# A change to a kernel

A Trainium2 kernel in Tile. Each change is traced through the code before it is run; then its result is given, and at the end why.

## The inputs

From the reference program:

~~~python
D_MODEL = 2048
BATCH = 1
SEQ = 256
DEPTH = 1
D_MIX = D_MODEL
D_SSM = D_MIX // 2
D_ATTN = D_MIX - D_SSM
HEAD_DIM = 64
N_HEADS = D_ATTN // HEAD_DIM
SSM_GROUP = 16
N_SSM_GROUPS = D_SSM // SSM_GROUP
SSM_STATE = 64
DILATIONS = ((128, 1), (512, 4), (2048, 16))
D_FF = ((8 * D_MODEL // 3 + 127) // 128) * 128
DT_MIN = 0.001
DT_MAX = 0.1
EPS = 1e-6
NEG_INF = -1e30
_first_inputs = first_inputs
_narrow_inputs = first_inputs
GRID_W = 64
CTX_LEN = 256
NH_A = 8
DK_A = 128
DV_A = 256
QK_A = NH_A * DK_A
V_A = NH_A * DV_A
CONV_W = 3
CHUNK = 64
M_INIT = -1e30
NH_B = 16
NKV_B = 4
HD_B = 128
Q_B = NH_B * HD_B
KV_B = NKV_B * HD_B
ROT_HALF = HD_B // 2
ROPE_THETA = 10000.0
Q_BLOCK = 128
ALPHA = (2 * DEPTH) ** 0.25
BETA = (8 * DEPTH) ** -0.25
KV_WIDTHS = (2 * QK_A, V_A, 4 * NH_A, KV_B, KV_B)
N_KV = 2 * QK_A + V_A + 4 * NH_A + 2 * KV_B
OUT_WIDTHS = (V_A, V_A, Q_B, Q_B, 2 * D_MODEL)
N_IN = N_KV + 2 * V_A + 2 * Q_B + 2 * D_MODEL
_drawn_inputs = setup_inputs
def setup_inputs(seed=0):
    out = dict(first_inputs(seed))
    for name, value in second_inputs(seed + 1).items():
        if name != "x":
            out[name + "_2"] = value
    return out
def setup_inputs(seed=0):
    import zlib
    import numpy as np
    out = dict(_drawn_inputs(seed))
    spreads = {}
    factors = {}
    for name, (base, spread) in spreads.items():
        noise = np.random.default_rng([zlib.crc32(name.encode()), seed]).standard_normal(out[name].shape)
        drawn = base * np.exp(spread * noise) if base else spread * noise
        out[name] = __import__('jax').numpy.asarray(drawn.astype(out[name].dtype))
    for name, factor in factors.items():
        out[name] = (out[name] * factor).astype(out[name].dtype)
    return out
~~~

## The kernel

This version passes the check below. Parts that the changes do not touch are left out, as marked.

~~~python
import math
from itertools import chain
import numpy as np
from concourse import mybir
import concourse.bass as bass
import concourse.tile as tile
F32 = mybir.dt.float32
F32R = mybir.dt.float32r
I32 = mybir.dt.int32
AF = mybir.ActivationFunctionType
OP = mybir.AluOpType
AX = mybir.AxisListType
PSUM = bass.MemoryType.PSUM
DRAM = bass.MemoryType.DRAM
P = 128
D = 2048
T = 256
FF = 5504
EPS = 1e-6
class Nul:
    def __getattr__(self, name):
        return self
    def __call__(self, *a, **k):
        return self
    def __getitem__(self, i):
        return self
    def __enter__(self):
        return self
    def __exit__(self, *a):
        return False
class Parts(tuple):
    pass
class Stream:
    RAW = 3
    HI = 4
    LO = 3
    def __init__(self, K, plan):
        self.K, self.plan = K, plan
        self.off, at = {}, {}
        for key in plan or []:
            if key not in self.off:
                name, k0, nk, n0, w = key
                self.off[key] = at.get(name, 0)
                at[name] = at.get(name, 0) + P * nk * w
        self.units = []
        for p, (name, k0, nk, n0, w) in enumerate(plan or []):
            for u in range(0, nk, 2):
                self.units.append((p, u, min(2, nk - u), w))
        self.asked, self.cur = [], 0
        self.nd = self.nh = self.ns = 0
        self.raw, self.parts = {}, {}
    def ask(self, key):
        if self.plan is None:
            self.asked.append(key)
        else:
            assert self.plan[len(self.asked)] == key, (key, self.plan[len(self.asked)])
            self.asked.append(key)
    def load(self, upto):
        K = self.K
        while self.nd < min(upto, len(self.plan)):
            key = self.plan[self.nd]
            name, k0, nk, n0, w = key
            r = K.raw.tile([P, 2048], F32, tag="raw", name="raw")
            src = K.a["w_" + name]
            ap = bass.AP(tensor=src.tensor, offset=src.offset + self.off[key], ap=[[nk * w, P], [1, nk * w]])
            K.nc.sync.dma_start(r[:, :nk * w], ap)
            self.raw[self.nd] = r
            self.nd += 1
    def round(self, upto):
        K = self.K
        while self.nh < min(upto, len(self.units)):
            p, u, nu, w = self.units[self.nh]
            if u == 0:
                self.load(p + self.RAW)
                self.raw.pop(p - 2, None)
            raw = self.raw[p][:, u * w:u * w + nu * w]
            hi = K.wpool.tile([P, 1024], F32R, tag="whi", name="whi", bufs=self.HI + 1)
            K.nc.scalar.activation(hi[:, :nu * w], raw, AF.Copy)
            self.parts[self.nh] = hi, raw, nu * w
            self.nh += 1
    def split(self, upto):
        K = self.K
        while self.ns < min(upto, len(self.units)):
            hi, raw, n = self.parts[self.ns]
            lo = K.wpool.tile([P, 1024], F32R, tag="wlo", name="wlo", bufs=self.LO + 1)
            K.nc.vector.tensor_sub(lo[:, :n], raw, hi[:, :n].bitcast(F32))
            self.parts[self.ns] = hi, lo
            self.ns += 1
    def unit(self):
        if self.plan is None:
            return Nul(), Nul()
        i = self.cur
        self.cur += 1
        self.round(i + 1 + min(self.HI, i + 1))
        self.split(i + 1 + min(self.LO, i + 1))
        return self.parts.pop(i)
class Core:
    def __init__(self, nc, tc, a, plan):
        self.nc, self.tc, self.a = nc, tc, a
        self.dry = plan is None
        self.stream = Stream(self, plan)
        self.now = 0
        self.later = []
        self.side = []
        self.load = 0.0
        self.share = 1350.0
    def pools(self, ctx):
        tp = lambda **k: ctx.enter_context(self.tc.tile_pool(**k))
        self.raw = tp(name="raw", bufs=Stream.RAW)
        self.wpool = tp(name="wpool", bufs=1)
        self.big = tp(name="big", bufs=10)
        self.mid = tp(name="mid", bufs=10)
        self.con = tp(name="con", bufs=1)
        self.sm = tp(name="sm", bufs=4)
        self.accp = tp(name="accp", bufs=2, space=PSUM)
        self.tps = tp(name="tps", bufs=4, space=PSUM)
        self.dram = tp(name="scr", bufs=1, space=DRAM)
    def b8(self, name, shape=(P, 2048), dt=F32):
        return self.big.tile(list(shape), dt, tag="b8", name=name)
    def m4(self, name, shape=(P, 1024), dt=F32):
        return self.mid.tile(list(shape), dt, tag="m4", name=name)
    def t1(self, name, shape=(P, 256), dt=F32):
        return self.sm.tile(list(shape), dt, tag="t1", name=name, bufs=6)
    def t2(self, name, shape=(P, 514), dt=F32):
        return self.sm.tile(list(shape), dt, tag="t2", name=name, bufs=3)
    def s(self, name, shape, dt=F32, bufs=4):
        return self.sm.tile(list(shape), dt, tag=name, name=name, bufs=bufs)
    def c(self, name, shape, dt=F32):
        return self.con.tile(list(shape), dt, tag=name, name=name)
    def ps(self, name="tp", shape=(P, 512)):
        return self.tps.tile(list(shape), F32, tag="tp", name=name)
    def defer(self, ticks, fn):
        self.later.append([self.now + ticks, fn])
    def spawn(self, gen, first=False):
        task = [self.now, gen, False]
        self.side.insert(0 if first else len(self.side), task)
        return task
    def step(self, task):
        try:
            r = next(task[1])
        except StopIteration:
            task[2] = True
            self.side.remove(task)
            return 0.0
        cost, lag = r if isinstance(r, tuple) else (r, 0)
        task[0] = self.now + lag
        return cost
    def tick(self):
        self.now += 1
        due = [l for l in self.later if l[0] <= self.now]
        self.later = [l for l in self.later if l[0] > self.now]
        for _, fn in due:
            fn()
        self.load = max(0.0, self.load - self.share)
        for task in list(self.side):
            while not task[2] and task[0] <= self.now and self.load < self.share:
                self.load += self.step(task)
    def flush(self):
        while self.later:
            l = min(self.later, key=lambda l: l[0])
            self.later.remove(l)
            l[1]()
    def finish(self, *tasks):
        while not all(task[2] for task in tasks):
            self.now += 1
            for task in tasks:
                if not task[2]:
                    self.step(task)
    def gemm(self, form, name, kts, n0, w, xT, evac, early=False):
        nc = self.nc
        acc = self.accp.tile([P, 2, 512], F32, tag="acc", name="acc")
        i, nK = 0, len(kts)
        while i < nK:
            ks = kts[i:i + (2 if early and i < 4 else 4)]
            self.stream.ask((name, ks[0], len(ks), n0, w))
            for u0 in range(0, len(ks), 2):
                hi, lo = self.stream.unit()
                for j in range(min(2, len(ks) - u0)):
                    xh, xl = xT[ks[u0 + j]]
                    first, last = i == 0, i == nK - 1
                    wh, wl = hi[:, j * w:(j + 1) * w], lo[:, j * w:(j + 1) * w]
                    if form == "B":
                        for t in range(2):
                            ts = slice(t * 128, t * 128 + 128)
                            o = acc[:, t, :w]
                            nc.tensor.matmul(o, xh[:, ts], wh, start=first, stop=False)
                            nc.tensor.matmul(o, xh[:, ts], wl, start=False, stop=False)
                            nc.tensor.matmul(o, xl[:, ts], wh, start=False, stop=last)
                    else:
                        for n in range(w // 128):
                            ns = slice(n * 128, n * 128 + 128)
                            o = acc[:, n // 2, n % 2 * 256:n % 2 * 256 + 256]
                            sk = dict(skip_group_check=True)
                            nc.tensor.matmul(o, wh[:, ns], xh, start=first and n % 2 == 0, stop=False, **sk)
                            nc.tensor.matmul(o, wh[:, ns], xl, start=False, stop=False, **sk)
                            nc.tensor.matmul(o, wl[:, ns], xh, start=False, stop=last, **sk)
                    i += 1
                self.tick()
        evac(acc)
    def new_xT(self, n=16, name="xT"):
        out = {}
        for k0 in range(0, n, 8):
            h = self.b8(name + "h", (P, 8, 256), F32R)
            l = self.b8(name + "l", (P, 8, 256), F32R)
            for k in range(min(8, n - k0)):
                out[k0 + k] = Parts((h[:, k, :], l[:, k, :]))
                out[k0 + k].two = tuple(z[:, k:min(k + 2, 8), :] for z in (h, l))
        return out
    def to_xT(self, src, kts, xT, gain=None):
        nc = self.nc
        for i in range(0, len(kts), 2):
            pair = kts[i:i + 2]
            p = self.ps("tr")
            for j, kt in enumerate(pair):
                for t in range(2):
                    o = j * 256 + t * 128
                    nc.tensor.transpose(p[:, o:o + 128], src(kt, t), self.ident[:])
            if gain is None and len(pair) == 2:
                hi, lo = xT[pair[0]].two
                p3 = p[:].rearrange("p (a b) -> p a b", a=2)
                nc.scalar.activation(hi, p3, AF.Copy)
                nc.vector.tensor_sub(lo, p3, hi.bitcast(F32))
                continue
            pj = lambda j: p[:, j * 256:j * 256 + 256]
            for j, kt in enumerate(pair):
                nc.scalar.activation(xT[kt][0], pj(j), AF.Copy, scale=gain(kt) if gain else 1.0)
            for j, kt in enumerate(pair):
                hi, lo = xT[kt]
                if gain is None:
                    nc.vector.tensor_sub(lo, pj(j), hi.bitcast(F32))
                else:
                    nc.vector.scalar_tensor_tensor(lo, pj(j), gain(kt), hi.bitcast(F32), op0=OP.mult, op1=OP.subtract)
    def rsqrt(self, x, shape, name):
        v = self.nc.vector
        i = self.s(name + "i", shape, I32)
        y = self.s(name + "y", shape)
        t = self.s(name + "t", shape)
        v.tensor_scalar(i[:], x.bitcast(I32), 1, None, op0=OP.logical_shift_right)
        v.tensor_scalar(y[:].bitcast(I32), i[:], -1.0, float(0x5f3759df), op0=OP.mult, op1=OP.add)
        for _ in range(3):
            v.tensor_mul(t[:], y[:], y[:])
            v.scalar_tensor_tensor(t[:], t[:], -0.5, x, op0=OP.mult, op1=OP.mult)
            v.scalar_tensor_tensor(y[:], t[:], 1.5, y[:], op0=OP.add, op1=OP.mult)
        return y
def chunks(total, w=512):
    return [(n, min(w, total - n)) for n in range(0, total, w)]
class Norm:
    def __init__(self, K, name, n):
        self.K, self.name = K, name
        self.ss = K.s(name + "ss", (P, 2, n), bufs=1)
    def add(self, t, i, x):
        j = self.K.m4("junk", (P, 512))
        self.K.nc.scalar.activation(j[:], x, AF.Square, accum_out=self.ss[:, t, i:i + 1])
    def mean(self, width):
        K, v = self.K, self.K.nc.vector
        m = K.s(self.name + "ms", (P, 2), bufs=1)
        v.tensor_reduce(m[:], self.ss[:], axis=AX.X, op=OP.add)
        v.tensor_scalar(m[:], m[:], 1.0 / width, EPS, op0=OP.mult, op1=OP.add)
        return m
    def done(self, width):
        K, m = self.K, self.mean(width)
        return K.rsqrt(m[:], (P, 2), self.name + "r")
def ffn(K, w, xT, rstd, h, finished, before_last=None):
# ... lines 264 to 267 left out
    kx = list(range(16))
    G = {}
    def gate_up(b):
        start, width = blocks[b]
        G[b] = K.new_xT(8, "gT")
        for c0, cw in chunks(width):
# ... lines 274 to 276 left out
            def ev_gate(acc):
                for t in range(2):
                    nc.scalar.activation(sg[:, t, :cw], acc[:, t, :cw], AF.Silu, scale=rstd()[:, t:t + 1])
            def ev_up(acc):
                for t in range(2):
                    nc.vector.scalar_tensor_tensor(g[:, t, :cw], acc[:, t, :cw], rstd()[:, t:t + 1], sg[:, t, :cw],
                                                   op0=OP.mult, op1=OP.mult)
            K.gemm("B", w + "_w_gate", kx, n0, cw, xT, ev_gate, early=w == "ffn1" and n0 == 0)
            K.gemm("B", w + "_w_up", kx, n0, cw, xT, ev_up)
            ks = [c0 // 128 + k for k in range(cw // 128)]
            def turn(g=g, ks=ks, c0=c0, Gb=G[b]):
                K.to_xT(lambda kt, t: g[:, t, kt * 128 - c0:kt * 128 - c0 + 128], ks, Gb)
            K.defer(2, turn)
    def down(b):
        k0, nk = blocks[b][0] // 128, blocks[b][1] // 128
        for i, (n0, nw) in enumerate(chunks(D)):
            def ev(acc):
                for t in range(2):
                    o = h[t][:, n0:n0 + nw]
                    nc.vector.scalar_tensor_tensor(o, acc[:, t, :nw], 0.5, o, op0=OP.mult, op1=OP.add)
                if b == nb - 1:
                    finished(i)
            K.gemm("B", w + "_w_down", [k0 + k for k in range(nk)], n0, nw, {k0 + k: G[b][k] for k in range(nk)}, ev)
# ... lines 300 to 306 left out
MAGIC = 12582912.0
# ... lines 308 to 310 left out
TWO_PI = 6.283185307179586
# ... lines 312 to 328 left out
def ssm_prep(K):
# ... lines 330 to 341 left out
    K.mag = K.c("mag", sh)
    K.turn = K.c("turn", sh)
# ... lines 344 to 376 left out
    o = K.dram.tile([2, P, 32, 32], F32, name="cfold")
    K.cfold = o
# ... lines 379 to 391 left out
    K.steps = K.t1("steps")
    nc.gpsimd.dma_start(K.steps[:], a["steps"])
    K.rot = K.dram.tile([16, P, 1024], F32, name="rot")
# ... lines 395 to 414 left out
def mod_vectors(K):
    nc = K.nc
    K.cs = K.c("cs", (P, 2, 16))
    nc.gpsimd.dma_start(K.cs[:, 0], K.a["c_x"])
    nc.gpsimd.dma_start(K.cs[:, 1], K.a["c_ctx"])
    yield 0, 4
    nc.scalar.activation(K.cs[:], K.cs[:], AF.Silu)
    K.modT = K.c("modT", (P, 2, 2, 16))
    K.gate = K.dram.tile([1, D], F32, name="gate")
# ... lines 424 to 434 left out
            def fetch(kt):
                if kt < 16:
                    raws[kt] = K.m4("mraw")
                    nc.sync.dma_start(raws[kt][:], a["w_mod"][kt * 128:kt * 128 + 128, n0:n0 + 1024])
# ... lines 439 to 468 left out
def layer_stats(K, x, name):
    v = K.nc.vector
    st = K.s(name + "st", (P, 4, 6), bufs=2)
    mv = K.s(name + "mv", (P, 2), bufs=2)
    e = K.s(name + "e", (P, 1), bufs=2)
    for q in range(4):
        v.bn_stats(st[:, q], x[:, q * 512:q * 512 + 512])
    v.bn_aggr(mv[:], st[:].rearrange("p a b -> p (a b)"))
    v.tensor_scalar(e[:], mv[:, 1:2], EPS, None, op0=OP.add)
    return mv, K.rsqrt(e[:], (P, 1), name + "q")
def ctx_norm(K):
    nc, v = K.nc, K.nc.vector
    K.cnorm = K.dram.tile([2, P, D], F32, name="cnorm")
    for t in range(2):
        x = K.b8("ctx")
        nc.gpsimd.dma_start(x[:], K.a["ctx"][t * 128:t * 128 + 128, :])
        yield 0, 3
        mv, r = layer_stats(K, x, "cn")
        yield 3500
        v.tensor_scalar(x[:], x[:], mv[:, 0:1], r[:], op0=OP.subtract, op1=OP.mult)
        nc.gpsimd.dma_start(K.cnorm[t], x[:])
        yield 1200
def token_row(K, r, name):
    nc = K.nc
    p = K.ps("row")
    for t in range(2):
        nc.tensor.transpose(p[:, t * 128:t * 128 + 128], r[:, t:t + 1].to_broadcast([P, P]), K.ident[:])
    row = K.s(name, (P, 256), bufs=1)
    nc.vector.tensor_copy(row[:], p[:, :256])
    return row
class TokenSquares:
    def __init__(self, K, name):
        self.K, self.name = K, name
        self.sum = None
    def add(self, x):
        K = self.K
        sq = K.t1("sq")
        K.nc.scalar.activation(sq[:], x, AF.Square)
        if self.sum is None:
            self.sum = sq
        else:
            K.nc.gpsimd.tensor_add(self.sum[:], self.sum[:], sq[:])
    def done(self, width):
        K, nc = self.K, self.K.nc
        p = K.ps("ssp")
        for t in range(2):
            nc.tensor.matmul(p[:, t:t + 1], self.sum[:, t * 128:t * 128 + 128], K.ones[:, 0:1], start=True, stop=True)
        m = K.s(self.name + "ms", (P, 2), bufs=1)
        nc.vector.tensor_scalar(m[:], p[:, 0:2], 1.0 / width, EPS, op0=OP.mult, op1=OP.add)
        return K.rsqrt(m[:], (P, 2), self.name + "r")
def ssm_states(K, uT):
    nc, v, a = K.nc, K.nc.vector, K.a
    B, C, E = {}, {}, {}
    def fetch(jp):
        if jp >= 16:
            return
        if jp % 2 == 0:
            kt = jp // 2
            B[kt] = K.t1("sB", (P, 2, 128))
            nc.gpsimd.dma_start(B[kt][:], a["s_b"][kt])
            C[kt] = K.t1("sC", (P, 2, 4, 32))
            for i in range(2):
                nc.gpsimd.dma_start(C[kt][:, i], K.cfold[i, :, 4 * kt:4 * kt + 4, :])
        E[jp] = K.m4("rot", (P, 2, 2, 256))
        nc.gpsimd.dma_start(E[jp][:].rearrange("p a b c -> p (a b c)"), K.rot[jp])
    def out(jp, re, im):
        kt, half = divmod(jp, 2)
        p = K.ps("sy")
        for ri, s in enumerate((re, im)):
            for j in range(2):
                q = 32 * (2 * half + j)
                nc.tensor.matmul(p[q:q + 32, :256], C[kt][:, ri, 2 * half + j], s[:, j], start=ri == 0, stop=ri == 1,
                                 skip_group_check=True)
        q = slice(64 * half, 64 * half + 64)
        v.scalar_tensor_tensor(uT[q, kt, :], uT[q, kt, :], K.ssd[q, kt:kt + 1], p[q, :256], op0=OP.mult, op1=OP.add)
# ... lines 544 to 586 left out
def ssm_gelu(K, uT, yT):
    nc, v = K.nc, K.nc.vector
    yT.update(K.new_xT(8, "yT"))
    for k in range(8):
        nc.scalar.activation(uT[:, k], uT[:, k], AF.Gelu_apprx_tanh)
        nc.scalar.activation(yT[k][0], uT[:, k], AF.Copy)
        v.tensor_sub(yT[k][1], uT[:, k], yT[k][0].bitcast(F32))
        if k % 2:
            yield 700
def attend1(K, qT, kT, vt, mix, sq):
    nc, v = K.nc, K.nc.vector
    COLS = (slice(0, 128), slice(128, 384))
    S, PT = {}, {}
    def products(kt):
        ps = [K.ps("ap") for e in range(2)]
        for t in range(2):
            for e in range(2):
                r = slice(64 * e, 64 * e + 64)
                nc.tensor.matmul(ps[e][:, COLS[t]], qT[r, kt, t * 128:t * 128 + 128], kT[r, kt, :128 * (t + 1)],
                                 start=t == 0, stop=True, skip_group_check=True)
        return ps
    def scores(kt, e, p):
# ... lines 609 to 619 left out
        yield 450
    def turn(kt):
        s = S.pop(kt)
        PT[kt] = K.m4("aPT", (P, 2, 384))
        for e in range(2):
            p = K.ps("apt")
            for i in range(3):
                o = slice(i * 128, i * 128 + 128)
                nc.tensor.transpose(p[:, o], s[:, e, o], K.ident[:])
            nc.scalar.activation(PT[kt][:, e], p[:, :384], AF.Copy)
# ... lines 630 to 641 left out
        hi, lo = mix[kt]
# ... lines 643 to 646 left out
    for kt in range(10):
# ... lines 648 to 656 left out
        if 0 <= kt - 1 < 8:
            turn(kt - 1)
            yield 0, 0 if kt < 7 else 2
def conv(K, acc, kts, y, scale):
    nc, v = K.nc, K.nc.vector
    for n, kt in enumerate(kts):
# ... lines 663 to 670 left out
        v.tensor_scalar(y, y, scale, None, op0=OP.mult)
    yield 700
DK = 128.0 ** -0.5
def ctx_columns(K, xT):
    nc, v = K.nc, K.nc.vector
    kx = list(range(16))
    K.ck = K.dram.tile([2, P, 1024], F32, name="ck")
    K.cv = K.dram.tile([2, P, 2048], F32, name="cv")
    K.cb = K.dram.tile([2, P, 1056], F32, name="cb")
    tasks = []
    for i in range(2):
        def after(acc, i=i):
            y = K.m4("cky", (P, 4, 256))
            yield from conv(K, acc, [8 + 4 * i + n for n in range(4)], y[:], DK)
            yield 0, 2
            z = K.m4("ckt", (P, 2, 512))
            for t in range(2):
                p = K.ps("ckp")
                for n in range(4):
                    nc.tensor.transpose(p[:, n * 128:n * 128 + 128], y[:, n, t * 128:t * 128 + 128], K.ident[:])
                nc.scalar.activation(z[:, t], p[:], AF.Copy)
                nc.gpsimd.dma_start(K.ck[t, :, i * 512:i * 512 + 512], z[:, t])
                yield 300
        def ev(acc):
            tasks.append(K.spawn(after(acc), first=True))
        K.gemm("T", "w_in_2", kx, 1024 + 512 * i, 512, xT, ev)
    def keep(dst, n0, w):
        def ev(acc):
            z = K.m4("ckeep", (P, 2, 512))
            nc.scalar.activation(z[:, :, :w], acc[:, :, :w], AF.Copy)
            for t in range(2):
                nc.gpsimd.dma_start(dst[t, :, n0:n0 + w], z[:, t, :w])
        return ev
    for n0 in range(0, 2048, 512):
        K.gemm("B", "w_in_2", kx, 2048 + n0, 512, xT, keep(K.cv, n0, 512))
    for n0, w in ((0, 288), (288, 256)):
        K.gemm("B", "w_in_2", kx, 4096 + n0, w, xT, keep(K.cb, n0, w))
    K.finish(*tasks)
def ctx_values(K, xT):
    nc = K.nc
    def ev(acc):
        z = K.m4("ckeep", (P, 2, 512))
        nc.scalar.activation(z[:], acc[:], AF.Copy)
        for t in range(2):
            nc.gpsimd.dma_start(K.cb[t, :, 544:1056], z[:, t])
    K.gemm("B", "w_in_2", list(range(16)), 4096 + 544, 512, xT, ev)
def ctx_again(K, xT):
    nc, v = K.nc, K.nc.vector
    for q in range(4):
        x = K.m4("ca", (P, 4, 256))
        nc.sync.dma_start(x[:], K.cuT[:, 4 * q:4 * q + 4, :])
        if q % 2 == 0:
            xT.update({4 * q + k: z for k, z in K.new_xT(8, "cT").items()})
        yield 0, 2
        for k in range(4):
            hi, lo = xT[4 * q + k]
            nc.scalar.activation(hi, x[:, k], AF.Copy)
            v.tensor_sub(lo, x[:, k], hi.bitcast(F32))
        yield 1300
def next_norm(K, h, gain, name, xT, R, spill=None):
    N = Norm(K, name, 4)
    def fin(i):
        c = slice(i * 512, i * 512 + 512)
        for t in range(2):
            N.add(t, i, h[t][:, c])
            if spill is not None:
                K.nc.gpsimd.dma_start(spill[t, :, c], h[t][:, c])
        if i == 0:
            xT.update(K.new_xT())
        src = lambda kt, t: h[t][:, kt * 128:kt * 128 + 128]
        K.defer(2, lambda: K.to_xT(src, [4 * i + q for q in range(4)], xT, gain=gain))
        if i == 3:
            R[name] = N.done(D)
    return fin
def constants(K):
    nc, a = K.nc, K.a
    K.ident = K.c("ident", (P, P))
    nc.sync.dma_start(K.ident[:], a["ident"])
    g = K.c("gains", (P, 3, 16))
    nc.gpsimd.dma_start(g[:], a["gains"])
    K.gain = lambda i: (lambda kt: g[:, i, kt:kt + 1])
def constants1(K):
    nc, a = K.nc, K.a
    yield 0, 6
    for name, shape in (("ones", (P, 1)), ("mask1", (P, 384)), ("halfpi", (P, 1)), ("ssd", (P, 8)), ("glub", (P, 8)),
                        ("gain_ssm", (P, 8)), ("gain_attn", (P, 8)), ("convw", (P, 4, 16))):
        t = K.c(name, shape)
        nc.gpsimd.dma_start(t[:], a[name])
        setattr(K, name, t)
def block1(K):
    nc, v, a = K.nc, K.nc.vector, K.a
    kx = list(range(16))
    h = [K.b8(f"h{t}") for t in range(2)]
    constants(K)
    for n in range(4):
        for t in range(2):
            c = slice(n * 512, n * 512 + 512)
            nc.sync.dma_start(h[t][:, c], a["x"][t * 128:t * 128 + 128, c])
        if n < 3 and not K.dry:
            K.stream.load((2, 3, 3)[n])
    xT = K.new_xT()
    N = Norm(K, "n1", 4)
    src = lambda kt, t: h[t][:, kt * 128:kt * 128 + 128]
    R = {}
    for n in range(4):
        turn = lambda n=n: K.to_xT(src, [4 * n + i for i in range(4)], xT, gain=K.gain(0))
        if n:
            K.defer(2 * n - 1, turn)
        else:
            turn()
        for t in range(2):
            K.defer(2 * n + 1, lambda n=n, t=t: N.add(t, n, h[t][:, n * 512:n * 512 + 512]))
    K.defer(8, lambda: R.update(n1=N.done(D)))
    K.share = 1060.0
    early = [K.spawn(chain(constants1(K), mod_vectors(K), ctx_norm(K), ssm_prep(K), mod_rows(K, (0, 1), (0, 1))))]
    K.hspill = K.dram.tile([2, P, D], F32, name="hspill")
    xT2 = {}
    ffn(K, "ffn1", xT, lambda: R["n1"], h, next_norm(K, h, K.gain(1), "n2", xT2, R, K.hspill))
    K.finish(*early)
    K.share = 1600.0
    r2 = R["n2"]
    K.defer(5, lambda: R.update(rb=token_row(K, r2, "rb")))
    uT, qT, kT = (K.b8(n, (P, 8, 256)) for n in ("uT", "qT", "kT"))
    vt = K.b8("vt", (P, 2, 1024))
    def keepT(dst, i):
        def ev(acc):
            for q in range(2):
                o = dst[:, 4 * i + 2 * q:4 * i + 2 * q + 2, :]
                v.tensor_tensor(o, acc[:, q].rearrange("p (a b) -> p a b", a=2), R["rb"][:, None, :].to_broadcast([P, 2, 256]),
                                op=OP.mult)
        return ev
    for dst, n0 in ((uT, 3072), (qT, 0), (kT, 1024)):
        for i in range(2):
            K.gemm("T", "w_in", kx, n0 + 512 * i, 512, xT2, keepT(dst, i))
        if dst is uT:
            ssm = K.spawn(ssm_states(K, uT))
    cT = {}
    K.cuT = K.dram.tile([P, 16, 256], F32, name="cuT")
    def ctx_load(z):
        x = K.m4("cu", (P, 2, 512))
        for t in range(2):
            nc.gpsimd.dma_start(x[:, t], K.cnorm[t, :, z * 512:z * 512 + 512])
        return x
    def ctx_turn(x, k0):
        p = K.ps("tr")
        for j in range(2):
            for t in range(2):
                o = j * 256 + t * 128
                nc.tensor.transpose(p[:, o:o + 128], x[:, t, (k0 % 4 + j) * 128:(k0 % 4 + j) * 128 + 128], K.ident[:])
        x2 = affine(K, p, k0, 1, cT)
        nc.gpsimd.dma_start(K.cuT[:, k0:k0 + 2, :], x2[:])
    def ctx_half(q, x):
        cT.update({8 * q + k: z for k, z in K.new_xT(8, "cT").items()})
        for z in range(2):
            for k in range(2):
                k0 = 8 * q + 4 * z + 2 * k
                K.defer(2 * z + k, lambda y=x[z], k0=k0: ctx_turn(y, k0))
    for i in range(2):
        def ev(acc):
            for t in range(2):
                nc.scalar.activation(vt[:, t, i * 512:i * 512 + 512], acc[:, t], AF.Copy, scale=r2[:, t:t + 1])
# ... lines 832 to 848 left out
    def add_to_h(rr, n0):
        def ev(acc):
            for t in range(2):
                o = h[t][:, n0:n0 + 512]
                v.scalar_tensor_tensor(o, acc[:, t], rr[:, t:t + 1], o, op0=OP.mult, op1=OP.add)
        return ev
    shift = {8 + k: x for k, x in mixA.items()}
    def attn_half(chunk):
        K.gemm("B", "w_out", [8 + k for k in range(8)], 512 * chunk, 512, shift, add_to_h(rA, 512 * chunk))
# ... lines 858 to 880 left out
        def ev(acc):
            tasks.append(K.spawn(glu_out(acc, i), first=True))
# ... lines 883 to 889 left out
    for i, n0 in enumerate(range(0, D, 512)):
        def ev(acc):
            add_to_h(rS, n0)(acc)
            fin(i)
        K.gemm("B", "w_out", list(range(8)), n0, 512, mixS, ev)
    return h, xT3, R
def affine(K, p, kt, row, dst):
    hi, lo = dst[kt].two
    x = K.t2("aff", (P, 2, 256))
    for j in range(2):
        scale, shift = (K.modT[:, row, i, kt + j:kt + j + 1] for i in (1, 0))
        K.nc.scalar.activation(x[:, j], p[:, j * 256:j * 256 + 256], AF.Identity, scale=scale, bias=shift)
    K.nc.vector.tensor_copy(hi, x[:])
    K.nc.vector.tensor_sub(lo, x[:], hi.bitcast(F32))
    return x
NQ, NV, NIF, NOA, NZA, NQB, NZB, NGA, NGB = 0, 2048, 4096, 5152, 7200, 9248, 11296, 13344, 15392
ALPHA = 2.0 ** 0.25
# ... lines 907 to 954 left out
    K.gr = b, a, M
    yield 3500
def rows_to_cols(K, rows, name):
    nc = K.nc
    out = K.s(name, (P, 2, 2, 8), bufs=1)
    p = K.ps("rc")
    for t in range(2):
        for d in range(2):
            o = (t * 2 + d) * 8
            nc.tensor.transpose(p[:, o:o + 8], rows[:, d, t * 128:t * 128 + 128], K.ident[0:8, 0:8])
    nc.vector.tensor_copy(out[:].rearrange("p t d h -> p (t d h)"), p[:, :32])
    return out
def ctx_post(K):
# ... lines 968 to 974 left out
    K.m0 = K.c("m0", (8, 2))
# ... lines 976 to 983 left out
    K.m0c = K.c("m0c", (P, 2, 8))
# ... lines 985 to 988 left out
    K.C0 = K.dram.tile([8, P, 2, 257], F32, name="C0")
# ... lines 990 to 1026 left out
    K.kbT = K.dram.tile([P, 4, 256], F32, name="kbT")
# ... lines 1028 to 1031 left out
def head_rms(K, x, name):
    nc, v = K.nc, K.nc.vector
    sq = K.m4("hsq", (P, 2, 512))
    nc.scalar.activation(sq[:], x[:], AF.Square)
    ss = K.s(name + "ss", (P, 8))
    v.tensor_reduce(ss[:], sq[:].rearrange("p t (h e) -> p (t h) e", h=4), axis=AX.X, op=OP.add)
    v.tensor_scalar(ss[:], ss[:], 1.0 / 128, EPS, op0=OP.mult, op1=OP.add)
    return K.rsqrt(ss[:], (P, 8), name)
# ... lines 1040 to 1096 left out
def attend2(K, lane, lanes, qT, kT, va):
    nc, v = K.nc, K.nc.vector
    def parts(x, hi, lo):
        nc.scalar.activation(hi, x, AF.Copy)
        v.tensor_sub(lo, x, hi.bitcast(F32))
    for g in range(lane, 4, lanes):
        O = K.m4("o2", (P, 2, 512))
# ... lines 1104 to 1106 left out
        for hh in range(4):
# ... lines 1108 to 1124 left out
            PT = K.m4("PT2", (P, 2, 512))
# ... lines 1126 to 1156 left out
    K.pick = K.c("pick", (8, 8), F32R)
# ... lines 1158 to 1160 left out
    K.mg = nM, aT, emT
    yield 100
def mlstm(K, qT, kT):
    nc, v = K.nc, K.nc.vector
    nM, aT, emT = K.mg
    PARTS = ((0, 0, 256), (256, 128, 128)), ((0, 0, 128), (128, 0, 256))
    def fetch(h):
        if h >= 8:
            return None
        x = K.m4("mvc", (P, 4, 257))
        nc.gpsimd.memset(x[:, 0:2, 256:257], 1.0)
        for t in range(2):
            nc.gpsimd.dma_start(x[:, t, 0:256], K.mv[t, :, h * 256:h * 256 + 256])
        nc.gpsimd.dma_start(x[:, 2:4], K.C0[h])
        return x
# ... lines 1176 to 1203 left out
    def rest(h, W, qi, x):
        H = K.t2("mH", (P, 2, 256))
# ... lines 1206 to 1247 left out
def constants2(K):
    nc, a = K.nc, K.a
    for name, shape in (("bif", (P, 32)), ("knw", (P, P)), ("gain_mh", (P, 16))):
        t = K.c(name, shape)
        nc.gpsimd.dma_start(t[:], a[name])
        setattr(K, name, t)
    K.qs = K.c("qs", (P, 2, 2, 16))
# ... lines 1255 to 1257 left out
    K.ropeq, K.ropek = (tab[:, 0], tab[:, 1]), (tab[:, 2], tab[:, 3])
# ... lines 1259 to 1269 left out
def residual_scale(K, ms):
    r = K.rsqrt(ms[:], (P, 2), "n4r")
    out = K.c("rscale", (P, 2))
    K.nc.vector.tensor_scalar(out[:], r[:], ALPHA, None, op0=OP.mult)
    return out
def block2(K, h, R):
    nc, v, a = K.nc, K.nc.vector, K.a
    kx = list(range(16))
# ... lines 1278 to 1281 left out
    def normed(q):
        for k0 in (4 * q, 4 * q + 2):
            p = K.ps("tr")
            for j in range(2):
                for t in range(2):
                    o = j * 256 + t * 128
                    nc.tensor.transpose(p[:, o:o + 128], z[q][:, t, (k0 % 4 + j) * 128:(k0 % 4 + j) * 128 + 128], K.ident[:])
            affine(K, p, k0, 0, uT)
    def norm(q):
        for t in range(2):
            c = slice(q * 512, q * 512 + 512)
            v.tensor_scalar(z[q][:, t], y[t][:, c], *mr[t], op0=OP.subtract, op1=OP.mult)
# ... lines 1294 to 1307 left out
    def ev_a(acc):
        v.tensor_copy(ifx[:], acc[:, :, 0:32])
        nc.scalar.activation(kraw[:, :, 0:256], acc[:, :, 32:288], AF.Copy)
    def ev_b(acc):
        nc.scalar.activation(kraw[:, :, 256:512], acc[:, :, :256], AF.Copy)
        tasks.append(K.spawn(key_norm(K, kraw, K.ropek, kT, 256)))
    def ev_c(acc):
        nc.scalar.activation(va[:, 2:4], acc[:], AF.Copy)
    for (n0, w), ev in (((0, 288), ev_a), ((288, 256), ev_b), ((544, 512), ev_c)):
        K.gemm("B", "w_in_2", kx, NIF + n0, w, uT, ev)
    for c in range(4):
        def ev(acc):
            x = K.m4("qraw", (P, 2, 512))
            nc.scalar.activation(x[:], acc[:], AF.Copy)
            tasks.append(K.spawn(query_prep(K, c, x, qT[c // 2])))
        K.gemm("B", "w_in_2", kx, NQB + 512 * c, 512, uT, ev)
    K.o2 = K.dram.tile([2, P, D], F32, name="o2")
    K.share = 1500.0
    mk, mq = K.b8("mk", (P, 8, 256)), K.b8("mq", (P, 8, 256))
    def ev_conv(dst, kt0):
        def ev(acc):
            y = dst[:, kt0 % 8:kt0 % 8 + 4, :]
            convs.append(K.spawn(conv(K, acc, [kt0 + n for n in range(4)], y, DK if dst is mk else None), first=True))
        return ev
# ... lines 1332 to 1339 left out
    K.mv = K.dram.tile([2, P, D], F32, name="mv")
    for n0 in range(0, D, 512):
        def ev(acc):
            z = K.m4("ckeep", (P, 2, 512))
            nc.scalar.activation(z[:], acc[:], AF.Copy)
            for t in range(2):
                nc.gpsimd.dma_start(K.mv[t, :, n0:n0 + 512], z[:, t])
# ... lines 1347 to 1349 left out
    K.hn = K.dram.tile([2, P, D], F32, name="hn")
    ml = [K.spawn(mlstm(K, mq, mk))]
    def turned(dst, n0, y, gain=None):
        ks = [n0 // 128 + k for k in range(4)]
        if ks[0] % 8 == 0:
            dst.update({ks[0] + k: x for k, x in K.new_xT(8, "wT").items()})
        K.to_xT(lambda kt, t: y[:, t, kt * 128 - n0:kt * 128 - n0 + 128], ks, dst, gain=gain)
    ybT = {}
    for n0 in range(0, D, 512):
# ... lines 1359 to 1363 left out
        def ev(acc):
            th = K.m4("th", (P, 2, 512))
            for t in range(2):
                nc.scalar.activation(th[:, t], acc[:, t], AF.Tanh, scale=0.5)
                v.scalar_tensor_tensor(th[:, t], th[:, t], 1.0, acc[:, t], op0=OP.add, op1=OP.mult)
            v.tensor_mul(o[:], o[:], th[:])
            K.defer(3, lambda n0=n0, o=o: turned(ybT, n0, o))
        K.gemm("B", "w_in_2", kx, NZB + n0, 512, uT, ev)
    K.mb = K.dram.tile([2, P, D], F32, name="mb")
    for n0 in range(0, D, 512):
        th = K.m4("thg", (P, 2, 512))
        def ev_g(acc):
            for t in range(2):
                nc.scalar.activation(th[:, t], acc[:, t], AF.Tanh, scale=0.5)
        def ev_w(acc):
            for t in range(2):
                v.scalar_tensor_tensor(th[:, t], th[:, t], 1.0, acc[:, t], op0=OP.add, op1=OP.mult)
                nc.gpsimd.dma_start(K.mb[t, :, n0:n0 + 512], th[:, t])
        K.gemm("B", "w_in_2", kx, NGB + n0, 512, uT, ev_g)
        K.gemm("B", "w_branch_b_2", kx, n0, 512, ybT, ev_w)
    tg = [K.b8("tg", (P, 2, 1024)) for _ in range(2)]
    for i, n0 in enumerate(range(0, D, 512)):
        def ev(acc):
            for t in range(2):
                nc.scalar.activation(tg[i // 2][:, t, i % 2 * 512:i % 2 * 512 + 512], acc[:, t], AF.Tanh, scale=0.5)
        K.gemm("B", "w_in_2", kx, NGA + n0, 512, uT, ev)
    K.finish(*ml)
    yaT = {}
    for n0 in range(0, D, 512):
# ... lines 1393 to 1395 left out
        def ev_o(acc):
            th = K.m4("th", (P, 2, 512))
            for t in range(2):
                nc.scalar.activation(th[:, t], acc[:, t], AF.Tanh, scale=0.5)
            v.scalar_tensor_tensor(hn[:], th[:], 1.0, hn[:], op0=OP.add, op1=OP.mult)
        def ev_z(acc):
            th = K.m4("th", (P, 2, 512))
            for t in range(2):
                nc.scalar.activation(th[:, t], acc[:, t], AF.Tanh, scale=0.5)
                v.scalar_tensor_tensor(th[:, t], th[:, t], 1.0, acc[:, t], op0=OP.add, op1=OP.mult)
            v.tensor_mul(hn[:], hn[:], th[:])
            K.defer(3, lambda n0=n0, hn=hn: turned(yaT, n0, hn, lambda kt: K.gain_mh[:, kt:kt + 1]))
        K.gemm("B", "w_in_2", kx, NOA + n0, 512, uT, ev_o)
        K.gemm("B", "w_in_2", kx, NZA + n0, 512, uT, ev_z)
    gate = K.b8("gate")
    nc.gpsimd.dma_start(gate[:], K.gate[0:1, :].to_broadcast([P, D]))
    v.tensor_scalar(gate[:], gate[:], 0.25, None, op0=OP.mult)
    mT = {}
    for i, n0 in enumerate(range(0, D, 512)):
        mb = K.m4("mbl", (P, 2, 512))
        for t in range(2):
            nc.gpsimd.dma_start(mb[:, t], K.mb[t, :, n0:n0 + 512])
        def ev(acc):
            m = K.m4("m", (P, 2, 512))
            for t in range(2):
                v.scalar_tensor_tensor(m[:, t], tg[i // 2][:, t, i % 2 * 512:i % 2 * 512 + 512], 1.0, acc[:, t],
                                       op0=OP.add, op1=OP.mult)
            v.scalar_tensor_tensor(m[:], m[:], 0.5, mb[:], op0=OP.mult, op1=OP.add)
            K.defer(2, lambda n0=n0, m=m: turned(mT, n0, m))
        K.gemm("B", "w_branch_a_2", kx, n0, 512, yaT, ev)
    r = [K.b8("r") for _ in range(2)]
    for t in range(2):
        nc.gpsimd.dma_start(r[t][:], K.x1[t])
        K.defer(4 + 2 * t, lambda t=t: v.tensor_scalar(r[t][:], r[t][:], R["r1"][:, t:t + 1], None, op0=OP.mult))
    lnw, x5, wb = K.b8("lnw"), K.b8("x5", (5, D)), K.b8("lnwb", (5, D), F32R)
    nc.gpsimd.dma_start(lnw[:], a["ln_w"].to_broadcast([P, D]))
    nc.gpsimd.dma_start(x5[0:3, :], a["ln_w"].to_broadcast([3, D]))
    nc.gpsimd.dma_start(x5[3:5, :], a["ln_b"].to_broadcast([2, D]))
    m5 = K.s("om5", (5, 2), bufs=1)
    v.tensor_add(m5[:, 0:1], K.ident[0:5, 1:2], K.ident[0:5, 4:5])
    v.tensor_scalar(m5[:, 1:2], m5[:, 0:1], -1.0, 1.0, op0=OP.mult, op1=OP.add)
    K.defer(8, lambda: v.tensor_copy(wb[:], x5[:]))
    K.defer(10, lambda: v.tensor_sub(x5[:], x5[:], wb[:].bitcast(F32)))
    K.defer(12, lambda: v.tensor_scalar(wb[:], wb[:].bitcast(F32), m5[:, 1:2], None, op0=OP.mult))
    K.defer(14, lambda: v.scalar_tensor_tensor(wb[:], x5[:], m5[:, 0:1], wb[:].bitcast(F32), op0=OP.mult, op1=OP.add))
    st = K.t1("ost", (P, 2, 8, 6))
    co = K.s("oco", (P, 2, 5), bufs=1)
    ch = K.s("och", (P, 2), F32R, bufs=1)
    nc.gpsimd.memset(co[:], 1.0)
    for n0, w in chunks(1536) + [(1536, 256), (1792, 256)]:
        def ev(acc):
            c = slice(n0, n0 + w)
            for t in range(2):
                z = K.m4("og2", (P, 512))
                v.tensor_tensor(z[:, :w], acc[:, t, :w], gate[:, c], op=OP.mult)
                v.tensor_add(r[t][:, c], r[t][:, c], z[:, :w])
                for b in range(n0, n0 + w, 256):
                    v.bn_stats(st[:, t, b // 256], r[t][:, b:b + 256])
            for t in range(2):
                nc.gpsimd.tensor_mul(r[t][:, c], r[t][:, c], lnw[:, c])
        K.gemm("B", "w_out_2", kx, n0, w, mT, ev)
    mv = K.s("omv", (P, 2, 2), bufs=1)
    e = K.s("oe", (P, 2), bufs=1)
    for t in range(2):
        v.bn_aggr(mv[:, t], st[:, t].rearrange("p a b -> p (a b)"))
    v.tensor_scalar(e[:], mv[:, :, 1], EPS, None, op0=OP.add)
    q = K.rsqrt(e[:], (P, 2), "oq")
    v.scalar_tensor_tensor(e[:], mv[:, :, 0], -1.0, q[:], op0=OP.mult, op1=OP.mult)
    v.tensor_copy(ch[:], e[:])
    v.tensor_copy(co[:, :, 0:2], ch[:, :, None].bitcast(F32).to_broadcast([P, 2, 2]))
    v.tensor_sub(co[:, :, 2], e[:], ch[:].bitcast(F32))
    p = K.ps("co")
    for t in range(2):
        nc.tensor.transpose(p[0:5, t * 128:t * 128 + 128], co[:, t], K.ident[:])
    L = K.t1("oL", (5, 256), F32R)
    v.tensor_copy(L[:], p[0:5, :256])
    for n0, w in chunks(D):
        c = slice(n0, n0 + w)
        for t in range(2):
            p = K.ps("fo")
            nc.tensor.matmul(p[:], L[:, t * 128:t * 128 + 128], wb[:, c], start=True, stop=True)
            v.scalar_tensor_tensor(r[t][:, c], r[t][:, c], q[:, t:t + 1], p[:], op0=OP.mult, op1=OP.add)
            nc.sync.dma_start(a["out"][t * 128:t * 128 + 128, c], r[t][:, c])
def last_norm(K, h, R):
    nc, v = K.nc, K.nc.vector
    N = Norm(K, "n4", 4)
    K.x1 = K.dram.tile([2, P, D], F32, name="x1")
    g = [K.m4("gfin") for _ in range(2)]
    for i in range(2):
        nc.gpsimd.dma_start(g[i][:], K.a["g_final"][:, i * 1024:i * 1024 + 1024].to_broadcast([P, 1024]))
    st = K.s("fst", (P, 2, 4, 6), bufs=1)
    def fin(i):
        c = slice(i * 512, i * 512 + 512)
        for t in range(2):
            N.add(t, i, h[t][:, c])
            v.tensor_mul(h[t][:, c], h[t][:, c], g[i // 2][:, i % 2 * 512:i % 2 * 512 + 512])
            v.bn_stats(st[:, t, i], h[t][:, c])
            nc.gpsimd.dma_start(K.x1[t, :, c], h[t][:, c])
        if i == 3:
            ms = N.mean(D)
            e = K.s("fe", (P, 2), bufs=1)
            mvs = K.s("fmv", (P, 2, 2), bufs=1)
            for t in range(2):
                v.bn_aggr(mvs[:, t], st[:, t].rearrange("p a b -> p (a b)"))
            v.scalar_tensor_tensor(e[:], ms[:], EPS, mvs[:, :, 1], op0=OP.mult, op1=OP.add)
            q = K.rsqrt(e[:], (P, 2), "fq")
            R["ms"], R["y"] = ms, h
            R["mr"] = [(mvs[:, t, 0:1], q[:, t:t + 1]) for t in range(2)]
    return fin
def program(K):
    from contextlib import ExitStack
    with ExitStack() as ctx:
# ... lines 1508 to 1510 left out
        K.share = 1100.0
# ... lines 1512 to 1514 left out
        def before_last():
            K.finish(post)
            again.append(K.spawn(ctx_again(K, R["cT"])))
            R["tabs"] = [K.spawn(rope_tables(K))]
        again = []
# ... lines 1520 to 1524 left out
def cols(g,n): return np.ascontiguousarray(np.asarray(g).reshape(n,128).T)
def pack(plan,W):
    out={}; seen=set()
    for key in plan:
        if key in seen: continue
        seen.add(key); n,k0,nk,n0,w=key
        out.setdefault(n,[]).append(W[n][k0*128:(k0+nk)*128,n0:n0+w].reshape(nk,128,w).transpose(1,0,2).reshape(-1))
    return {"w_"+n:np.concatenate(v) for n,v in out.items()}
def small(I):
    f=np.float32
    a={"x":I["x"][0],"ctx":I["ctx_2"][0]}
    a["ident"]=np.eye(128,dtype=f); a["ones"]=np.ones((128,1),f)
    t=np.arange(256)[:,None]; s=np.arange(256)[None]; d=t-s
    c=((d>=0)&(d<=128)).astype(int)+((d>=0)&(d%4==0))+((d>=0)&(d%16==0))
# ... lines 1539 to 1545 left out
    st=lambda x: np.ascontiguousarray(x.reshape(32,128).T)
    a["s_lr"]=st(I["ssm_a_re"][0]); a["s_li"]=st(I["ssm_a_im"][0])
    a["s_ld"]=st(np.repeat(I["ssm_log_dt"][0],64))
    for n,k in(("s_cre","ssm_c_re"),("s_cim","ssm_c_im")):
        z=np.zeros((2,64,32,2,16),f)
        C=I[k][0].reshape(32,2,16,64)
# ... lines 1552 to 1579 left out
_W = {
# ... lines 1581 to 1585 left out
def kernel(**inputs):
    import concourse.bacc as bacc
    from concourse.bass_utils import run_bass_kernel_spmd
    I = {k: np.asarray(v) for k, v in inputs.items()}
    dry = Core(Nul(), Nul(), Nul(), None)
# ... lines 1591 to 1597 left out
    aps = {k: nc.dram_tensor(k, v.shape, mybir.dt.from_np(v.dtype), kind="ExternalInput").ap() for k, v in arrays.items()}
    aps["out"] = nc.dram_tensor("out", (T, D), F32, kind="ExternalOutput").ap()
# ... lines 1600 to 1604 left out
~~~

## The check

Each version is built for the chip and then run in the instruction-level simulator with its race detector on. The run must end, and the outputs must be finite and agree with the reference within bounds. A version can fail by a data race, a semaphore race, a deadlock, NaN or inf, wrong values, a read of memory that it has not written, or a refusal by the build. The simulator fills memory that was never written with NaN and refuses most reads of bytes that still belong to an earlier tile. Tile gives a tile its slot at its first write; tiles of one tag take their slots in the order in which the code first writes them, while other ready work may be reordered; a deadlock over slots is found when the kernel is built.

## Change 1, to the kernel above

~~~diff
--- before.py
+++ after.py
@@ -197,6 +197,25 @@
                     i += 1
                 self.tick()
         evac(acc)
+    def gemm_apart(self, name, kts, n0, w, xT, evac, mid, at):
+        nc = self.nc
+        acc = self.accp.tile([P, 2, 512], F32, tag="acc", name="acc")
+        ops = []
+        for i in range(0, len(kts), 4):
+            ks = kts[i:i + 4]
+            self.stream.ask((name, ks[0], len(ks), n0, w))
+            for u0 in range(0, len(ks), 2):
+                hi, lo = self.stream.unit()
+                for j in range(2):
+                    ws = slice(j * w, j * w + w)
+                    xh, xl = xT[ks[u0 + j]]
+                    ops += [(xh, hi[:, ws]), (xh, lo[:, ws]), (xl, hi[:, ws])]
+        for t in range(2):
+            for i, (x, z) in enumerate(ops):
+                if t and i == at:
+                    mid()
+                nc.tensor.matmul(acc[:, t, :w], x[:, t * 128:t * 128 + 128], z, start=i == 0, stop=i == len(ops) - 1)
+            evac(acc, t)
     def new_xT(self, n=16, name="xT"):
         out = {}
         for k0 in range(0, n, 8):
@@ -768,6 +787,12 @@
             nc.sync.dma_start(h[t][:, c], a["x"][t * 128:t * 128 + 128, c])
         if n < 3 and not K.dry:
             K.stream.load((2, 3, 3)[n])
+    warm = K.s("warm", (P, 1), bufs=1)
+    v.memset(warm[:], 0.0)
+    nc.scalar.activation(warm[:], warm[:], AF.Copy)
+    if not K.dry:
+        K.stream.round(1)
+        K.stream.split(1)
     xT = K.new_xT()
     N = Norm(K, "n1", 4)
     src = lambda kt, t: h[t][:, kt * 128:kt * 128 + 128]
@@ -1437,45 +1462,67 @@
     K.defer(8, lambda: v.tensor_copy(wb[:], x5[:]))
     K.defer(10, lambda: v.tensor_sub(x5[:], x5[:], wb[:].bitcast(F32)))
     K.defer(12, lambda: v.tensor_scalar(wb[:], wb[:].bitcast(F32), m5[:, 1:2], None, op0=OP.mult))
-    K.defer(14, lambda: v.scalar_tensor_tensor(wb[:], x5[:], m5[:, 0:1], wb[:].bitcast(F32), op0=OP.mult, op1=OP.add))
+    K.defer(13, lambda: v.scalar_tensor_tensor(wb[:], x5[:], m5[:, 0:1], wb[:].bitcast(F32), op0=OP.mult, op1=OP.add))
     st = K.t1("ost", (P, 2, 8, 6))
     co = K.s("oco", (P, 2, 5), bufs=1)
-    ch = K.s("och", (P, 2), F32R, bufs=1)
     nc.gpsimd.memset(co[:], 1.0)
-    for n0, w in chunks(1536) + [(1536, 256), (1792, 256)]:
+    def ev_part(acc, t, n0, w):
+        c = slice(n0, n0 + w)
+        z = K.m4("og2", (P, 512))
+        v.tensor_tensor(z[:, :w], acc[:, t, :w], gate[:, c], op=OP.mult)
+        v.tensor_add(r[t][:, c], r[t][:, c], z[:, :w])
+        for b in range(n0, n0 + w, 256):
+            v.bn_stats(st[:, t, b // 256], r[t][:, b:b + 256])
+    def weigh(t, n0, w):
+        nc.gpsimd.tensor_mul(r[t][:, n0:n0 + w], r[t][:, n0:n0 + w], lnw[:, n0:n0 + w])
+    for n0, w in chunks(1536) + [(1536, 256)]:
         def ev(acc):
-            c = slice(n0, n0 + w)
-            for t in range(2):
-                z = K.m4("og2", (P, 512))
-                v.tensor_tensor(z[:, :w], acc[:, t, :w], gate[:, c], op=OP.mult)
-                v.tensor_add(r[t][:, c], r[t][:, c], z[:, :w])
-                for b in range(n0, n0 + w, 256):
-                    v.bn_stats(st[:, t, b // 256], r[t][:, b:b + 256])
-            for t in range(2):
-                nc.gpsimd.tensor_mul(r[t][:, c], r[t][:, c], lnw[:, c])
+            for t in range(2):
+                ev_part(acc, t, n0, w)
+            for t in range(2):
+                weigh(t, n0, w)
         K.gemm("B", "w_out_2", kx, n0, w, mT, ev)
-    mv = K.s("omv", (P, 2, 2), bufs=1)
-    e = K.s("oe", (P, 2), bufs=1)
-    for t in range(2):
-        v.bn_aggr(mv[:, t], st[:, t].rearrange("p a b -> p (a b)"))
-    v.tensor_scalar(e[:], mv[:, :, 1], EPS, None, op0=OP.add)
-    q = K.rsqrt(e[:], (P, 2), "oq")
-    v.scalar_tensor_tensor(e[:], mv[:, :, 0], -1.0, q[:], op0=OP.mult, op1=OP.mult)
-    v.tensor_copy(ch[:], e[:])
-    v.tensor_copy(co[:, :, 0:2], ch[:, :, None].bitcast(F32).to_broadcast([P, 2, 2]))
-    v.tensor_sub(co[:, :, 2], e[:], ch[:].bitcast(F32))
-    p = K.ps("co")
-    for t in range(2):
-        nc.tensor.transpose(p[0:5, t * 128:t * 128 + 128], co[:, t], K.ident[:])
-    L = K.t1("oL", (5, 256), F32R)
-    v.tensor_copy(L[:], p[0:5, :256])
+    q, L = {}, {}
+    def stats(acc, t):
+        ev_part(acc, t, 1792, 256)
+        weigh(t, 1792, 256)
+        mv = K.s("omv", (P, 2), bufs=2)
+        e, y = K.s("oe", (P, 1), bufs=2), K.s("oqy", (P, 1), bufs=2)
+        i, m = K.s("oqi", (P, 1), I32, bufs=2), K.s("oqt", (P, 1), bufs=2)
+        v.bn_aggr(mv[:], st[:, t].rearrange("p a b -> p (a b)"))
+        v.tensor_scalar(e[:], mv[:, 1:2], EPS, None, op0=OP.add)
+        v.tensor_scalar(i[:], e[:].bitcast(I32), 1, None, op0=OP.logical_shift_right)
+        v.tensor_scalar(y[:].bitcast(I32), i[:], -1.0, float(0x5f3759df), op0=OP.mult, op1=OP.add)
+        v.tensor_scalar(e[:], e[:], -0.5, None, op0=OP.mult)
+        for _ in range(3):
+            v.scalar_tensor_tensor(m[:], y[:], e[:], y[:], op0=OP.mult, op1=OP.mult)
+            v.scalar_tensor_tensor(y[:], m[:], 1.5, y[:], op0=OP.add, op1=OP.mult)
+        q[t] = y
+        v.scalar_tensor_tensor(m[:], mv[:, 0:1], -1.0, y[:], op0=OP.mult, op1=OP.mult)
+        v.tensor_copy(co[:, t, 0:2].bitcast(F32R), m[:].to_broadcast([P, 2]))
+        v.tensor_sub(co[:, t, 2:3], m[:], co[:, t, 0:1])
+    def turn(t):
+        p = K.ps("co")
+        nc.tensor.transpose(p[0:5, :128], co[:, t], K.ident[:])
+        L[t] = K.t1("oL", (5, 128), F32R)
+        v.tensor_copy(L[t][:], p[0:5, :128])
+    K.gemm_apart("w_out_2", kx, 1792, 256, mT, stats, lambda: turn(0), 42)
     for n0, w in chunks(D):
         c = slice(n0, n0 + w)
-        for t in range(2):
-            p = K.ps("fo")
-            nc.tensor.matmul(p[:], L[:, t * 128:t * 128 + 128], wb[:, c], start=True, stop=True)
-            v.scalar_tensor_tensor(r[t][:, c], r[t][:, c], q[:, t:t + 1], p[:], op0=OP.mult, op1=OP.add)
-            nc.sync.dma_start(a["out"][t * 128:t * 128 + 128, c], r[t][:, c])
+        p = K.ps("fo")
+        z = K.m4("oz", (P, 512))
+        nc.scalar.activation(z[:], r[0][:, c], AF.Copy, scale=q[0][:])
+        nc.tensor.matmul(p[:], L[0][:], wb[:, c], start=True, stop=False)
+        nc.tensor.matmul(p[:], K.ident[:], z[:], start=False, stop=True)
+        nc.scalar.activation(r[0][:, c], p[:], AF.Copy)
+        nc.sync.dma_start(a["out"][0:128, c], r[0][:, c])
+    turn(1)
+    for n0, w in chunks(D):
+        c = slice(n0, n0 + w)
+        p = K.ps("fo")
+        nc.tensor.matmul(p[:], L[1][:], wb[:, c], start=True, stop=True)
+        v.scalar_tensor_tensor(r[1][:, c], r[1][:, c], q[1][:], p[:], op0=OP.mult, op1=OP.add)
+        nc.sync.dma_start(a["out"][128:256, c], r[1][:, c])
 def last_norm(K, h, R):
     nc, v = K.nc, K.nc.vector
     N = Norm(K, "n4", 4)
~~~

### Trace

1. Hunks in order.
 - `gemm_apart`: new method. One `acc` tile (tag "acc", two banks), 16 k-tiles in four stream keys, eight units (tags "whi", "wlo"), then all matmuls of t=0, then all of t=1, with `mid()` before op 42 of t=1.
 - `block1`: new [P,1] tile "warm", written by VectorE and then ScalarE; `stream.round(1)` and `stream.split(1)` are called early.
 - `block2`: the last deferral of `wb` moves from 14 to 13, and `och` is dropped.
 - `block2`: the chunk at 1792 leaves the loop and goes through `gemm_apart`. `ev_part`, `weigh`, `stats` and `turn` replace the joint statistics.
 - Final loop: t=0 uses two matmuls and ScalarE; t=1 keeps the old VectorE form. `q` and `L` become dicts.

2. Plan consistency. The old call `K.gemm("B", "w_out_2", kx, 1792, 256, ...)` with `early=False` asked keys (k0 = 0, 4, 8, 12; nk 4; w 256). `ks = kts[i:i + 4]` asks the same keys. The dry pass goes through the same method: `hi, lo` are `Nul`, slicing returns `Nul`, and `mT` holds two-part tuples. Every chunk has four k-tiles, so `range(2)` in place of `min(2, ...)` is exact. There are 8 units, each adding 2×3 = 6 entries, so `ops` has 48. The last has i = 47, where `stop` is set.

3. Slots. Let b be the first unit of `gemm_apart`. "whi" has 5 slots and "wlo" has 4. `unit()` for b rounds through b+4, whose slot belonged to b-1 and is freed by the preceding gemm. `unit()` for b+1 writes hi b+5, which needs the slot of hi b, and writes lo b+4, which needs the slot of lo b. The TensorE readers of hi b and lo b are ops 0..5 of t=0 and of t=1, all later in the code. Is this a slot cycle?
 In strict code order on TensorE it would be: t=0 ops 24..29 read lo b+4, lo b+4 waits for lo b, and lo b is last read by t=1 ops 0..5, which stand after t=0 op 47.

4. Are the t=1 ops tied behind the t=0 ops? Those of unit b write `acc[:, 1, :256]`. `acc` is [P,2,512] fp32, 4096 bytes per partition, so t=0 is one bank and t=1 the other. `start=i == 0` of t=1 clears only its own bank, as the Trainium skill's PSUM page states for trn2. They read hi b, lo b and `mT`, and no result of t=0. `evac(acc, 0)` touches bank 0 only. So they are ready work while lo b+4 waits, and Tile may order ready work freely; first writes within one tag keep code order.
 Progress: t=0 runs units b..b+3, t=1 unit b runs and frees hi b and lo b, lo b+4 and hi b+5 are written, and so on. For the last trip, lo b+7 needs lo b+3, freed by t=1 ops 18..23. `mid` stands before op 42, the first op of b+7, and binds none of ops 0..41 by data. The chain ends.

5. Does a slot ever wait on a reader traced later in the passing code? In an interior `unit(i)`, `round(i+5)` may load raw key p+2 into the slot of key p-1 while the split of unit i+3, which reads that key, is emitted afterwards. So a release follows its accessors and not trace position. That inversion crosses engines; the one in step 3 also needs a reorder inside TensorE, which remains the main risk.
 The "raw" tag itself: the last key is loaded when unit b+2 is rounded, within `unit(b-2)`, and needs key q's slot, whose readers are the rounds and splits of b and b+1. Lo b+1 needs lo b-3, freed by an earlier gemm. No cycle.

6. `mid` and banks. `turn(0)` transposes into a "tp" tile, its own bank, while the group in bank 1 of `acc` is open; zero regions differ. "tp" has 4 slots, and the order is co, four fo, co, four fo, each read soon after. `accp` uses 2×2 banks and `tps` 4, eight in all, unchanged.

7. Ticks. `gemm_apart` never calls `tick`. The four earlier gemms give 4×8 = 32 ticks; the deferrals run at 8, 10, 12, 13, and `r[1]` is scaled at 6, before the first `ev` at tick 8. The last `turned(mT, ...)` fires on tick 2 of the first gemm, before its k-tiles 12..15 are named. All are emitted before `wb` is read.

8. Early stream. `load(3)` has issued three keys, so `round(1)` finds `raw[0]`, and its `load(0 + 3)` adds nothing. `split(1)` writes lo 0. The first `unit()` continues with `round(2)` and pops `parts[0]`. The dry pass is guarded. `warm` is memset before the activation reads it.

9. `stats`. `st[:, t, 0..7]` is filled: 0..5 by three 512 chunks, 6 by 1536, 7 by 1792, and `ev_part` runs before `bn_aggr`. `weigh` is traced after `bn_stats` reads the same columns. In the reciprocal root, `i` takes e's bits before `e` becomes -0.5·e. Then m = y·e·y = -0.5·x·y², and y = (m + 1.5)·y, the same Newton step, three times. "omv", "oe", "oqy", "oqi", "oqt" have two buffers for two calls, so `q[0]` and `q[1]` live on.

10. `co`. `co[:, t, 0:2].bitcast(F32R)` receives m rounded, replacing `ch`; column 2 is m minus column 0, and columns 3 and 4 keep the memset 1.0. Rows of `L[t]` are therefore hi, hi, residual, 1, 1. `wb` has lo in rows 1 and 4 by `m5` (ident columns 1 and 4), hence w hi, w lo, w hi, b hi, b lo. The product equals the old one. A bitcast output is already used in `y[:].bitcast(I32)`.

11. Final t=0. z = r·q by `AF.Copy` with a [P,1] scale, a form `to_xT` has. The first matmul, K=5 and M=128, starts the bank; the second, K=128 and M=128 with `ident`, adds z without `start`. Both cover all 128 partitions and 512 columns, so every bit is set and the sum is r·q + L·wb. Operand types are F32R pair, then F32 pair; neither matmul mixes types inside itself. The Trainium skill does not say that one group must keep one dtype.
 Could the two row spans collide? Its PSUM page names different row tiles into one bank as unsafe. A 128-row operand covers the rows the 5-row one uses, and its TensorE page has matmuls completing in order. The two follow each other.
 ScalarE reads p and rewrites r[0] after z has read it; the DMA follows.

12. Final t=1 keeps one PSUM operand and [P,1] scalar `q[1][:]`. `turn(1)` is traced after `stats` of t=1. "t1" holds `st` and two L tiles of 6 slots; "oz" fits "m4". The tag growth is a few small columns.

13. Weighing: no value, race or unwritten read appears. The riskiest access is lo b+4 taking the slot of lo b, closed by `acc[:, t, :w]`, whose t=1 bank lets those matmuls run early; a builder stricter about TensorE order would give a slot deadlock. Second is the mixed-dtype group of step 11. A pass is forecast.

Verdict before the run: it passes the check (chance of passing: 80 in 100).

### Result

The version deadlocked.

~~~text
DeadlockException: Deadlock detected!
Tile whi_25977 (needed by I-25978, InstActivation from kernel.py::78) is waiting for a slot of tag 'whi' (without tag= or offset=, a tile's tag is its name) of pool 'wpool' (bufs=5); all of that tag's slots are held by whi_25896, whi_25912, whi_25930, whi_25946, whi_25973.
Tile wlo_25979 (needed by I-25980, InstTensorTensor from kernel.py::86) is waiting for a slot of tag 'wlo' (without tag= or offset=, a tile's tag is its name) of pool 'wpool' (bufs=4); all of that tag's slots are held by wlo_25914, wlo_25932, wlo_25948, wlo_25975.
If the tiles on a line above must be live at the same time, raise bufs= for their tag or give some of them another tag.
  line 1647, in kernel: with tile.TileContext(nc) as tc:
~~~

## Trying a fix

Step 3 found the cycle and step 13 named the risk. whi_25977 is hi b+5, waiting on held hi b to b+4; wlo_25979 is lo b+4, waiting on lo b to b+3. Step 4's early t=1 run never came, so t=1 of units b to b+3 must be traced first.

~~~diff
--- before.py
+++ after.py
@@ -202,4 +202,8 @@
         acc = self.accp.tile([P, 2, 512], F32, tag="acc", name="acc")
         ops = []
+        half, total = 3 * len(kts) // 2, 3 * len(kts)
+        def product(t, n):
+            x, z = ops[n]
+            nc.tensor.matmul(acc[:, t, :w], x[:, t * 128:t * 128 + 128], z, start=n == 0, stop=n == total - 1)
         for i in range(0, len(kts), 4):
             ks = kts[i:i + 4]
@@ -211,10 +215,13 @@
                     xh, xl = xT[ks[u0 + j]]
                     ops += [(xh, hi[:, ws]), (xh, lo[:, ws]), (xl, hi[:, ws])]
-        for t in range(2):
-            for i, (x, z) in enumerate(ops):
-                if t and i == at:
-                    mid()
-                nc.tensor.matmul(acc[:, t, :w], x[:, t * 128:t * 128 + 128], z, start=i == 0, stop=i == len(ops) - 1)
-            evac(acc, t)
+                for t in range(2 if len(ops) <= half else 1):
+                    for n in range(len(ops) - 6, len(ops)):
+                        product(t, n)
+        evac(acc, 0)
+        for n in range(half, total):
+            if n == at:
+                mid()
+            product(1, n)
+        evac(acc, 1)
     def new_xT(self, n=16, name="xT"):
         out = {}
~~~

Units b to b+3 now finish both banks as they arrive. Only b+4 to b+7 stay for t=1: four hi of five slots, four lo of four, and the stream ends there. Both groups lie in separate banks, and t=0 still closes 24 matmuls before t=1, with mid before op 42. No space is added. What remains is a second fault behind the build, chiefly the F32R and F32 matmuls in one group or the bitcast write of co. Chance of passing: 82 in 100.

The patched version passed the check.

The run confirms that finishing both banks for b to b+3 clears both slot waits and that no second fault shows in the check; the patched version was not run on a chip. It cures the fault. "must be traced first" is too strong: more slots, if they fit, would do too. Given up is overlap: 24 t=1 matmuls, where the change had 48, now follow `evac(acc, 0)`, 18 of them before `mid`.

## Why change 1 failed

The rule is about lifetime in code order: a tile's slot is free only after its last reader, and, where TensorE keeps its code order, a reader placed behind a matmul that waits for that slot cannot free it. The slot counts come from `bufs=self.HI + 1` and `bufs=self.LO + 1`. That TensorE kept its code order is inferred, since the message names no matmul. Before the change, `gemm` ran both t inside each unit, so a unit's last reader came before the next unit's matmuls.

On a chip. The build stops while the instructions are being ordered, so no program exists and nothing reaches a chip.

The trace in hindsight. Step 4 went wrong. It dissolved step 3's cycle on "Tile may order ready work freely". The check says only that other ready work may be reordered, which permits a move and does not promise it to break a slot cycle. Bank independence of `acc[:, 1, :256]` meant that the t=1 matmuls of unit b need no result of t=0. It did not show that they would be placed first, so the step's "Progress" chain had no support either. Step 13 named the right risk, but its clause that the t=1 bank "lets those matmuls run early" repeats step 4's mistake.

Comparing eight units with five and four slots under `for t in range(2):` outside `for i, (x, z) in enumerate(ops):` showed the danger before the run.

Step 5's raw-load inversion is across engines, as the step itself says, and lent no support to a reorder inside TensorE. The second risk named, step 11's mixed-dtype group, is left as it was by the patch, and the patched version passed the check.

To carry over. When a change makes a second pass on the same engine reread streamed tiles, count the tiles live until that pass against `bufs` in code order, and do not rely on the scheduler moving the second pass forward to free slots.
